# Deferring and tying the stores of the gated activation blocks in the first feed-forward pass (stage_p1)

A Trainium2 kernel in Tile, reviewed for correctness before it was run.

## The reference

~~~python
import math
import jax, jax.numpy as jnp
from jax import lax
import numpy as np
D_MODEL = 1024
BATCH = 1
SEQ = 2048
DEPTH = 1
D_MIX = D_MODEL
HEAD_DIM = 64
N_Q_HEADS = 8
N_KV_HEADS = 2
Q_PER_KV = N_Q_HEADS // N_KV_HEADS
D_ATTN = N_Q_HEADS * HEAD_DIM
D_CONV = D_MIX - D_ATTN
CONV_WIDTH = 31
WINDOW = 128
BLOCK = 128
N_BUCKETS = 32
MAX_EXACT = N_BUCKETS // 2
MAX_DISTANCE = 128
D_FF = int(math.ceil(8 * D_MODEL / 3 / 256) * 256)
EPS = 1e-6
D_Q = N_Q_HEADS * HEAD_DIM
D_KV = N_KV_HEADS * HEAD_DIM
D_IN = D_Q + 2 * D_KV + 2 * D_CONV
kernel_name = "hymba_conformer_swa_sink_hybrid"
def rms_norm(x, g):
    xf = x.astype(jnp.float32)
    y = xf * lax.rsqrt(jnp.mean(xf * xf, axis=-1, keepdims=True) + EPS)
    return (y * g.astype(jnp.float32)).astype(x.dtype)
def layer_norm(x, g, b):
    xf = x.astype(jnp.float32)
    mu = jnp.mean(xf, axis=-1, keepdims=True)
    var = jnp.mean(jnp.square(xf - mu), axis=-1, keepdims=True)
    y = (xf - mu) * lax.rsqrt(var + EPS)
    return (y * g.astype(jnp.float32) + b.astype(jnp.float32)).astype(x.dtype)
def t5_causal_bucket(dist):
    is_small = dist < MAX_EXACT
    d = jnp.maximum(dist, 1).astype(jnp.float32)
    large = MAX_EXACT + (jnp.log(d / MAX_EXACT) / math.log(MAX_DISTANCE / MAX_EXACT)
                         * (N_BUCKETS - MAX_EXACT)).astype(jnp.int32)
    large = jnp.minimum(large, N_BUCKETS - 1)
    return jnp.where(is_small, dist, large)
def conformer_conv(u, conv_dw, conv_dw_b, conv_ln_g, conv_ln_b, w_conv_pw):
    a, gate = jnp.split(u, 2, axis=-1)
    h = a * jax.nn.sigmoid(gate)
    h = lax.conv_general_dilated(
        h, conv_dw[:, None, :].astype(h.dtype), window_strides=(1,),
        padding=[(CONV_WIDTH - 1, 0)],
        dimension_numbers=("NWC", "WIO", "NWC"),
        feature_group_count=D_CONV) + conv_dw_b
    h = jax.nn.silu(layer_norm(h, conv_ln_g, conv_ln_b))
    return h @ w_conv_pw
def sliding_window_attention(q, k, v, attn_sinks, rel_bias):
    B, S = q.shape[0], q.shape[1]
    nb = S // BLOCK
    qb = q.reshape(B, nb, BLOCK, N_KV_HEADS, Q_PER_KV, HEAD_DIM)
    pad = ((0, 0), (BLOCK, 0), (0, 0), (0, 0))
    kp, vp = jnp.pad(k, pad), jnp.pad(v, pad)
    def band(t):
        prev = t[:, :S].reshape(B, nb, BLOCK, N_KV_HEADS, HEAD_DIM)
        cur = t[:, BLOCK:].reshape(B, nb, BLOCK, N_KV_HEADS, HEAD_DIM)
        return jnp.concatenate([prev, cur], axis=2)
    kb, vb = band(kp), band(vp)
    scale = 1.0 / math.sqrt(HEAD_DIM)
    s = jnp.einsum("bnqhgd,bnkhd->bnhgqk", qb, kb).astype(jnp.float32) * scale
    qi = jnp.arange(BLOCK)[:, None]
    kj = jnp.arange(2 * BLOCK)[None, :]
    dist = qi + BLOCK - kj
    in_band = (dist >= 0) & (dist < WINDOW)
    bucket = t5_causal_bucket(jnp.maximum(dist, 0))
    bias = rel_bias.astype(jnp.float32)[bucket]
    bias = jnp.transpose(bias, (2, 0, 1)).reshape(N_KV_HEADS, Q_PER_KV, BLOCK, 2 * BLOCK)
    blk = jnp.arange(nb)[:, None, None]
    valid = in_band[None] & ((blk > 0) | (kj[None] >= BLOCK))
    s = jnp.where(valid[None, :, None, None], s + bias, -jnp.inf)
    sink = attn_sinks.astype(jnp.float32).reshape(N_KV_HEADS, Q_PER_KV, 1, 1)
    m = jnp.maximum(jnp.max(s, axis=-1, keepdims=True), sink)
    p = jnp.exp(s - m)
    denom = jnp.sum(p, axis=-1, keepdims=True) + jnp.exp(sink - m)
    p = (p / denom).astype(v.dtype)
    o = jnp.einsum("bnhgqk,bnkhd->bnqhgd", p, vb)
    return o.reshape(B, S, N_Q_HEADS * HEAD_DIM)
def setup_inputs(seed: int = 0) -> dict:
    key = jax.random.key(seed)
    ks = jax.random.split(key, 20)
    f = jnp.float32
    nrm = lambda k, shp, sc: jax.random.normal(k, shp, f) * sc
    gain = lambda k, n: 1.0 + 0.05 * jax.random.normal(k, (n,), f)
    return {
        "x": jax.random.normal(ks[0], (BATCH, SEQ, D_MODEL), f),
        "mix_pre_g": gain(ks[1], D_MODEL),
        "mix_post_g": gain(ks[2], D_MODEL),
        "ffn_pre_g": gain(ks[3], D_MODEL),
        "ffn_post_g": gain(ks[4], D_MODEL),
        "w_in": nrm(ks[5], (D_MODEL, D_IN), D_MODEL ** -0.5),
        "conv_dw": nrm(ks[6], (CONV_WIDTH, D_CONV), CONV_WIDTH ** -0.5),
        "conv_dw_b": nrm(ks[7], (D_CONV,), 0.02),
        "conv_ln_g": gain(ks[8], D_CONV),
        "conv_ln_b": nrm(ks[9], (D_CONV,), 0.02),
        "w_conv_pw": nrm(ks[10], (D_CONV, D_CONV), D_CONV ** -0.5),
        "attn_sinks": nrm(ks[11], (N_Q_HEADS,), 0.5),
        "rel_bias": nrm(ks[12], (N_BUCKETS, N_Q_HEADS), 0.5),
        "w_out": nrm(ks[13], (D_MIX, D_MODEL), D_MIX ** -0.5),
        "w_gate": nrm(ks[14], (D_MODEL, D_FF), D_MODEL ** -0.5),
        "w_up": nrm(ks[15], (D_MODEL, D_FF), D_MODEL ** -0.5),
        "w_down": nrm(ks[16], (D_FF, D_MODEL), D_FF ** -0.5),
    }
def reference(x, mix_pre_g, mix_post_g, ffn_pre_g, ffn_post_g, w_in, conv_dw, conv_dw_b,
              conv_ln_g, conv_ln_b, w_conv_pw, attn_sinks, rel_bias, w_out,
              w_gate, w_up, w_down):
    B, S, _ = x.shape
    h = x
    for _layer in range(DEPTH):
        hn = rms_norm(h, mix_pre_g)
        proj = hn @ w_in
        q = proj[..., :D_Q].reshape(B, S, N_Q_HEADS, HEAD_DIM)
        k = proj[..., D_Q:D_Q + D_KV].reshape(B, S, N_KV_HEADS, HEAD_DIM)
        v = proj[..., D_Q + D_KV:D_Q + 2 * D_KV].reshape(B, S, N_KV_HEADS, HEAD_DIM)
        u = proj[..., D_Q + 2 * D_KV:]
        attn_out = sliding_window_attention(q, k, v, attn_sinks, rel_bias)
        conv_out = conformer_conv(u, conv_dw, conv_dw_b, conv_ln_g, conv_ln_b, w_conv_pw)
        mixed = jnp.concatenate([attn_out, conv_out], axis=-1) @ w_out
        h = h + rms_norm(mixed, mix_post_g)
        hn = rms_norm(h, ffn_pre_g)
        ff = (jax.nn.silu(hn @ w_gate) * (hn @ w_up)) @ w_down
        h = h + rms_norm(ff, ffn_post_g)
    return h
_drawn_inputs = setup_inputs
def setup_inputs(seed=0):
    import zlib
    import numpy as np
    out = dict(_drawn_inputs(seed))
    spreads = {}
    factors = {'conv_ln_b': 3.676, 'attn_sinks': 8.0}
    for name, (base, spread) in spreads.items():
        noise = np.random.default_rng([zlib.crc32(name.encode()), seed]).standard_normal(out[name].shape)
        drawn = base * np.exp(spread * noise) if base else spread * noise
        out[name] = __import__('jax').numpy.asarray(drawn.astype(out[name].dtype))
    for name, factor in factors.items():
        out[name] = (out[name] * factor).astype(out[name].dtype)
    return out
~~~

## The kernel before

This version passed the check below.

Parts that the change does not touch are left out, as marked.

~~~python
import math
from contextlib import ExitStack, contextmanager
import numpy as np
import concourse.bacc as bacc
import concourse.bass as bass
import concourse.tile as tile
from concourse import bass_utils, mybir
from concourse._compat import with_exitstack
from concourse.masks import make_identity
F32 = mybir.dt.float32
F32R = mybir.dt.float32r
BF16 = mybir.dt.bfloat16
I8 = mybir.dt.int8
I32 = mybir.dt.int32
AF = mybir.ActivationFunctionType
ALU = mybir.AluOpType
PSUM = bass.MemoryType.PSUM
DRAM = bass.MemoryType.DRAM
S = 2048
D = 1024
DFF = 2816
P = 128
T = 512
NT = S // T
KC = D // P
NF = DFF // P
TAPS = 31
HALO = TAPS - 1
EPS = 1e-6
AHEAD_OF_ALL = 1 << 20
NEG = -1e30
@with_exitstack
def layer_kernel(ctx, tc, x, xT, cols, rows, sinks, relb, onehot, w_in, w_pw, w_out, w_gate, w_up, w_down, out):
    nc = tc.nc
    ctx.enter_context(nc.allow_non_contiguous_dma(reason="broadcast and skewed constant loads"))
    cst = ctx.enter_context(tc.tile_pool(name="cst", bufs=1))
    sb = ctx.enter_context(tc.tile_pool(name="sb", bufs=1))
    ps = ctx.enter_context(tc.tile_pool(name="ps", bufs=1, space=PSUM))
    dr = ctx.enter_context(tc.tile_pool(name="dr", bufs=1, space=DRAM))
# ... lines 40 to 44 left out
    BUFS = dict(x=4, p=4, wx=1, gb=2, hl=8, ql=4, chl=6, mid=4, mb=3, fa=4, at=2, fc=5, glu=2, yt=1, raw=2, w=3, vd=1, kk=1, wz=2)
    def t_(tag, shape, dt=F32):
        return sb.tile(list(shape), dt, tag=tag, name=nm(tag), bufs=BUFS[tag])
# ... lines 48 to 55 left out
    def sm(n, dt=F32):
        kind = "A" if lab[0][0] == "G" else lab[0][0]
        return sb.tile([P, 8], dt, tag="sm" + kind, name=nm("sm"), bufs={"C": 8, "W": 4}.get(kind, 16))[:, 0:n]
    def bank(tag, bufs):
        return ps.tile([P, T], F32, tag=tag, name=nm(tag), bufs=bufs)
    mm = lambda: bank("mm", 4)
    tr = lambda: bank("tr", 3)
    ct = lambda: bank("ct", 1)
    act = nc.scalar.activation
    def square(x, width=D, **kw):
        act(t_("kk", (P, D), BF16)[:, 0:width], x, AF.Square, **kw)
    paced = [False]
    pace = {"main": None, "tied": None}
    def dve(op):
        def emit(*args, **kw):
# ... lines 71 to 73 left out
            elif pace["main"] is not None and pace["main"] is not pace["tied"]:
                tc.add_manual_dep(
# ... lines 76 to 79 left out
                )
                pace["tied"] = pace["main"]
            return r
        return emit
# ... lines 84 to 103 left out
    def behind(r, others):
        for x in others:
            if x is not None:
                tc.add_manual_dep(
# ... lines 108 to 111 left out
                )
    def tied(r):
        if lead_pe[0] is not None and lead_pe[0] is not r:
            after_first(lead_pe[0], r)
        return r
    later = []
    def defer(n, emit):
        later.append([n, emit])
    def run_later():
# ... lines 121 to 178 left out
    def after_first(first, r):
        tc.add_manual_dep(
# ... lines 181 to 192 left out
    lo_in = dr.tile([2 * KC - 2, 2, P, T], F32, name="lo_in")
    lo_out = dr.tile([2, KC, P, T], F32, name="lo_out")
    ident = cst.tile([P, P], F32, name="ident")
    make_identity(nc, ident)
    NCOL = cols.shape[1]
    colt = cst.tile([P, NCOL], F32, name="colt")
# ... lines 199 to 208 left out
    ones = cst.tile([P, 1], F32, name="ones")
# ... lines 210 to 218 left out
    lnh = cst.tile([P, 8], F32, name="lnh")
    vts(lnh, colt[:, 20:28], 0.5, None, ALU.mult)
    snk = cst.tile([P, 8], F32, name="snk")
    nc.sync.dma_start(snk, sinks.partition_broadcast(P))
    nsnk = cst.tile([P, 8], F32, name="nsnk")
    vts(nsnk, snk, -1.0, None, ALU.mult)
    mixT = dr.tile([KC, P, S], F32, name="mixT")
    h_scr = dr.tile([S, D], F32, name="h_scr")
    w_join = dr.tile([4, P, D], F32, name="w_join")
    neg = cst.tile([P, 1], F32, name="neg")
    nc.vector.memset(neg, NEG)
    upper = cst.tile([P, P], I8, name="upper")
# ... lines 231 to 237 left out
    glu_scr = dr.tile([4, P, S], F32, name="glu_scr")
    hn_scr = dr.tile([S, D], F32, name="hn_scr")
    y_scr = dr.tile([4, P, S], F32, name="y_scr")
    qs = {}
    started = set()
    def load_x(t):
        lab[0] = f"A{t}"
        xs = []
        for i in range(4):
            xt = f4("x", (P, 2, T))
            r = nc.sync.dma_start(xt, xT[2 * i : 2 * i + 2, :, t * T : (t + 1) * T].rearrange("c p t -> p c t"))
            if t == 1:
                tied(r)
            xs.append(xt)
        started.add(f"x{t}")
        return [xs]
    rn = {}
    def row_norms(ts, tag):
# ... lines 256 to 258 left out
        for i in range(n):
            xt = f4(tag)
            r0 = ts[0] * T + i * P
            tied(nc.sync.dma_start(xt, x[r0 : r0 + P]))
            square(xt, accum_out=ssq[:, i : i + 1])
        r = rsqrt(ssq, n, D)
# ... lines 265 to 298 left out
    def split_x(t, xs, rb, ks):
        lab[0] = f"A{t}"
        hn = []
        for k in ks:
# ... lines 303 to 307 left out
            else:
                r = stt(xk, xk, g_pre[:, k : k + 1], rb, ALU.mult, ALU.mult)
                if t == 2:
                    tied(r)
                act(hk[:, 0], xk, AF.Copy)
                vtt(hk[:, 1], xk, hk[:, 0].bitcast(F32), ALU.subtract)
            hn.append(hk)
        return hn
    def stage_a(t, hn, before_kv, hooks, post=None):
        L = f"A{t}"
# ... lines 318 to 416 left out
    def stage_b(t):
        L = f"B{t}"
# ... lines 419 to 547 left out
    def stage_taps(t):
        L = f"C{t}"
# ... lines 550 to 564 left out
    def stage_tail(t):
        L = f"C{t}"
# ... lines 567 to 592 left out
    def conv_tail(t, yt):
        L = f"C{t}"
# ... lines 595 to 625 left out
    def stage_join():
# ... lines 627 to 630 left out
        def load(i):
            if i < len(srcs):
                lab[0] = "J0"
                raws[i] = spare_tile() if i % 2 else f4("wx", (P, 2, T))
                tied(nc.sync.dma_start(raws[i], srcs[i]))
        load(0)
        load(1)
        yield JL
        right = []
        for k in range(4):
            for n in range(2):
                lab[0] = "J0"
                right.append(split_w(raws[k][:, n], "mid" if k < 2 else "chl", on_pool=False))
            yield JS
            load(k + 2)
# ... lines 646 to 662 left out
    def stage_x():
        lab[0] = "X0"
        rel = cst.tile([32, 8], F32, name="rel")
# ... lines 666 to 672 left out
        b_scr = dr.tile([8, 2 * P], F32, name="b_scr")
# ... lines 674 to 713 left out
    def weigh_row(acc, gb):
        for n in range(2):
            cs = slice(n * T, (n + 1) * T)
            tied(vtt(acc[:, cs], acc[:, cs], gb[n], ALU.mult))
    def stage_w(w, spill, G, atag, htag, mtag, bank_of, norm=None):
        L = f"W{w}"
# ... lines 720 to 762 left out
    w_tsum = dr.tile([4, 4, P, T], F32, name="w_tsum")
    lo_tsum = dr.tile([4, 4, P, T], F32, name="lo_tsum")
    OWN = {0: (0, 0), 1: (1, 0), 6: (1, 1)}
    SUM = {2: 1, 3: 2, 4: 3, 5: 0}
    def stage_wsums():
        for k in range(4):
            lab[0] = "W9"
            t, u = f4("wz", (P, 2, T)), f4("wz", (P, 2, T))
            for to, src in ((t, w_out[k]), (u, w_join[k])):
                tied(nc.sync.dma_start(to, src.rearrange("p (a b) -> p a b", a=2)))
            yield 5
            b11, b12, b21, b22 = t[:, 0], t[:, 1], u[:, 0], u[:, 1]
            for to, o, p_, q_ in ((0, b11, b12, b11), (2, b12, b22, b12), (1, b22, b22, b11), (3, b21, b21, b22)):
                lab[0] = "W9"
                vtt(o, p_, q_, ALU.subtract)
                nc.gpsimd.dma_start(w_tsum[to, k], o)
                yield 1
    def stage_ws(w, norm=None):
        L = f"W{w}"
        lab[0] = L
        if w == 2:
            acc = [f4("mid") for _ in range(4)]
        else:
            pair_ = t_("yt", (P, 4, 4 * P)).rearrange("p (a b) t -> p a (b t)", a=2)
# ... lines 787 to 888 left out
    def norm_w(w, spill, acc, mtag, gb):
        L = f"W{w}"
# ... lines 891 to 909 left out
        for s in range(4):
            lab[0] = L
            r0 = w * T + s * P
            if w > 1:
                for n in range(2):
                    cs = slice(n * T, (n + 1) * T)
                    tied(stt(acc[s][:, cs], acc[s][:, cs], r[:, s : s + 1], ahead[n], ALU.mult, ALU.add))
                if s < 3:
                    ahead = rows_in(s + 1)
# ... lines 919 to 922 left out
            if s == (2 if mtag == "fa" else 0):
                xt = f4("wx")
                nc.sync.dma_start(xt, x[r0 : r0 + P])
                tied(stt(acc[s], acc[s], r[:, s : s + 1], xt, ALU.mult, ALU.add))
            else:
                for n in range(2):
                    cs = slice(n * T, (n + 1) * T)
                    xt = f2(mtag if s == 1 or w > 1 else "fc" if w else "fa")
                    nc.sync.dma_start(xt, x[r0 : r0 + P, cs])
                    tied(stt(acc[s][:, cs], acc[s][:, cs], r[:, s : s + 1], xt, ALU.mult, ALU.add))
            nc.sync.dma_start(h_scr[r0 : r0 + P], acc[s])
            square(acc[s], accum_out=ssq2[:, s : s + 1])
# ... lines 935 to 959 left out
    OPTAG = {
        0: dict(B11=["x"] * 4, B21=["hl"] * 4, T1=["mb", "mb", "ql", "mid"], T2=["ql", "ql", "ql", "mid"],
                T3=["p", "p", "p", "mid"], T4=["yt", "yt", "p", "mid"], B22=["hl"] * 4),
        2: dict(B11=["ql"] * 4, B21=["mid"] * 4, T1=["hl"] * 4, T2=["hl"] * 4, T3=["x"] * 4,
                T4=["yt", "yt", "mb", "mb"], B22=["p"] * 4),
    }
    COLTAG = ["fc", "at", "fc", "at"]
# ... lines 967 to 984 left out
    def stage_h_plain(ws, ops, n, off):
        L = f"H{ws[0]}"
# ... lines 987 to 996 left out
    def stage_h_sums(ws, ops):
        L = f"H{ws[0]}"
# ... lines 999 to 1011 left out
            b = op_tile(ws, ops, "B22", k, spare)
            act(b[:, 0], b22, AF.Copy, scale=g2)
            yield 1.5
            lab[0] = L
            stt(r[:, 0], b12, g1, own[0], ALU.mult, ALU.subtract)
            stt(t[:, 0], b22, g2, r[:, 0], ALU.mult, ALU.subtract)
            stt(r[:, 1], b22, g2, r[:, 1], ALU.mult, ALU.subtract)
            stt(b[:, 1], b22, g2, b[:, 0].bitcast(F32), ALU.mult, ALU.subtract)
            vtt(t[:, 1], own[1], t[:, 0], ALU.subtract)
            yield 3
            for n, x in (("T1", r[:, 0]), ("T2", t[:, 0]), ("T3", r[:, 1]), ("T4", t[:, 1])):
                lab[0] = L
                o = op_tile(ws, ops, n, k, spare)
                act(o[:, 0], x, AF.Copy)
                lo(x, o, False)
                yield 0.8
    STEPS = [("A", "A11", "B11"), ("C", "S1", "T1"), ("B", "S2", "T2"), ("A", "A12", "B21"),
             ("B", "S3", "T3"), ("C", "S4", "B22"), ("B", "A22", "T4")]
    MATS = [(src, pr) for pr in range(NF // 2) for src in (w_gate, w_up)]
    def product(o, w, op, first):
        n = 0
        for k in range(4):
            ks = slice(k * P, (k + 1) * P)
            for a, b in ((0, 0), (0, 1), (1, 0)):
                mat(o, w[:, a, ks], op[k][:, b], start=first and n == 0, stop=n == 11, skip_group_check=not first)
                n += 1
    def stage_pre(ws, ops, mid, keep):
        PRE, two = PRES[ws[0]], TWO[ws[0]]
        L = f"F{ws[0]}"
        seq = [(m, half) for half in range(2) for m in range(two)]
        for m in range(two, PRE, 2):
            seq += [(m + j, half) for half in range(2) for j in range(2)]
        raws, wops, kept, seeded = {}, {}, {}, {}
        def load(q):
            if q < len(seq) and q % 2 == 0:
                lab[0] = L
                m, half = seq[q]
                raw = t_("raw", (P, 2, T))
                for j in range(2):
                    src, pr = MATS[m + j]
                    nc.sync.dma_start(raw[:, j], src[2 * pr][:, half * T : (half + 1) * T])
                raws[q] = raw
        def stored(q):
            return q == len(seq) or q < len(seq) and seq[q][1] and seq[q][0] < two
        def fetch(q):
            if stored(q):
                lab[0] = L
                kept[q] = f2("gb")
                nc.sync.dma_start(kept[q], keep[seq[q][0] if q < len(seq) else 0])
        def split(q):
            if q < len(seq) and q % 2 == 0:
                lab[0] = L
                wops[q], wops[q + 1] = split_pair(raws.pop(q))
        def seed(q):
            if q < len(seq) and stored(q):
                lab[0] = L
                seeded[seq[q][0]] = mm()
                act(seeded[seq[q][0]], kept.pop(q), AF.Copy)
        load(0)
        load(2)
        for q in range(3):
            split(q)
        for q, (m, half) in enumerate(seq):
            started.add(f"P{ws[0]}.{q}")
            bn = "B21" if half else "B11"
            if len(ops.get(bn, ())) < 4:
                lh.until(f"{bn}.{ws[0]}")
            split(q + 3)
            load(q + 4)
            if stored(q + 2) and not stored(q + 1):
                fetch(q + 2)
            seed(q + 1)
            fetch(q + 3)
            lab[0] = L
            o = seeded.pop(m) if half else mm()
            product(o, wops.pop(q), ops[bn], not half)
            if not half:
                u = f2("fa")
                act(u, o, AF.Copy)
                nc.scalar.dma_start(keep[m], u)
                if m >= two:
                    seeded[m] = mm()
                    act(seeded[m], o, AF.Copy)
            else:
                if MATS[m][0] is w_gate:
                    sg = f2("fa")
                    act(sg, o, AF.Silu)
                else:
                    vtt(sg, sg, o, ALU.mult)
                    nc.sync.dma_start(mid[0, MATS[m][1]], sg)
            yield 2.76
        early[ws[0]] = kept.pop(len(seq))
    early = {}
    def stage_p1(ws, ops, mid, keep):
        PRE = PRES[ws[0]]
        L = f"F{ws[0]}"
        raws = {}
        todo = []
        for m in range(len(MATS)):
            st = [1, 2, 4, 5, 6] if m < PRE else [0, 1, 3, 2, 4, 5, 6]
            todo += [(m, j, i, len(st)) for j, i in enumerate(st)]
        def loads(m):
            if m < len(MATS):
                lab[0] = L
                src, pr = MATS[m]
                r0 = t_("raw", (P, 2, T))
                nc.sync.dma_start(r0, src[2 * pr].rearrange("p (a b) -> p a b", a=2))
                r1 = t_("chl", (P, 2, T))
                nc.sync.dma_start(r1, src[2 * pr + 1].rearrange("p (a b) -> p a b", a=2))
                raws[m] = dict(A11=r0[:, 0], A12=r0[:, 1], A21=r1[:, 0], A22=r1[:, 1], A1=r0, A2=r1)
        def sums(m):
            if m < len(MATS):
                lab[0] = L
                r = raws[m]
                s12 = r["S12"] = t_("chl", (P, 2, T))
                r["S1"], r["S2"] = s12[:, 0], s12[:, 1]
                vtt(r["S1"], r["A21"], r["A22"], ALU.add)
                vtt(r["S2"], r["S1"], r["A11"], ALU.subtract)
                s34 = r["S34"] = t_("chl", (P, 2, T))
                r["S3"], r["S4"] = s34[:, 0], s34[:, 1]
                tt = vtt
                tt(r["S3"], r["A11"], r["A21"], ALU.subtract)
                tt(r["S4"], r["A12"], r["S2"], ALU.subtract)
        wops = {}
        kept = {}
        def split(q):
            if q < len(todo):
                m, j, i, n = todo[q]
                lab[0] = L
                if i in (0, 1, 4):
                    wops[m, i], wops[m, {0: 3, 1: 2, 4: 5}[i]] = split_pair(raws[m][{0: "A1", 1: "S12", 4: "S34"}[i]])
                elif i == 6:
                    (wops[m, i],) = split_pair(raws[m]["A2"][:, 1:2], n_=1)
        seeded = {}
        def fetch(m):
            if m < PRE:
                lab[0] = L
                kept[m] = f2("kk")
                nc.sync.dma_start(kept[m], keep[m])
        def seed(m):
            if m < PRE:
                lab[0] = L
                seeded[m] = mm()
                act(seeded[m], kept.pop(m), AF.Copy)
                fetch(m + 1)
        loads(0)
        sums(0)
        for q in range(AHEAD):
            split(q)
        loads(1)
        kept[0] = early.pop(ws[0])
        seed(0)
        sg = {}
        for q, (m, j, i, nst) in enumerate(todo):
            pre = m < PRE
            gate = MATS[m][0] is w_gate
            pr = MATS[m][1]
            run_later()
            split(q + AHEAD)
            lab[0] = L
            which, an, bn = STEPS[i]
            if len(ops.get(bn, ())) < 4:
                lh.until(f"S{ws[0]}")
                lab[0] = L
            if j == 0:
                bk = {}
                if not gate:
                    blocks = {}
                    if pre:
                        blocks[3] = f2("fa")
                        nc.sync.dma_start(blocks[3], mid[0, pr])
                if pre:
                    bk["B"] = seeded.pop(m)
            first = which not in bk
            if first:
                bk[which] = mm()
            o = bk[which]
            product(o, wops.pop((m, i)), ops[bn], first)
            if i == 0:
                bk["B"] = mm()
                act(bk["B"], o, AF.Copy)
            elif i == 1:
                y5 = f2("gb")
                act(y5, o, AF.Copy)
            elif i == 2:
                x2 = f2("at")
                act(x2, o, AF.Copy)
            else:
                v = {4: y5, 5: x2}.get(i, o)
                if v is not o:
                    vtt(v, v, o, ALU.add)
                if gate:
                    s = f2("fa")
                    act(s, v, AF.Silu)
                    sg[i] = s
                else:
                    s = sg.pop(i)
                    vtt(s, s, v, ALU.mult)
                    blocks[i] = s
                    if i in (3, 4, 6):
                        nc.sync.dma_start(mid[{3: 0, 4: 4, 6: 1}[i], pr], s)
                    if i == 5:
                        a11, a22, a21 = blocks[3], blocks[4], s
                        for to, o_, p_, op, q_ in ((5, a22, a21, ALU.add, a22), (3, a21, a11, ALU.subtract, a21),
                                                   (2, a11, a22, ALU.subtract, a11)):
                            vtt(o_, p_, q_, op)
                            defer(2, lambda a=mid[to, pr], o_=o_: tied(nc.sync.dma_start(a, o_)))
                    if i == 6:
                        vtt(s, s, blocks[3], ALU.subtract)
                        defer(2, lambda a=mid[6, pr], s=s: tied(nc.sync.dma_start(a, s)))
            if j == nst - 4:
                sums(m + 1)
            if j == nst - 2:
                seed(m + 1)
            if j == nst - 1:
                loads(m + 2)
            yield 2.76
        run_later()
        run_later()
    def stage_tsums(td):
        L = "G0"
        for pr in range(NF // 2):
            lab[0] = L
            wx = f4("wx", (P, 2, T))
            b = [wx[:, 0], wx[:, 1], f2("fc"), f2("fc")]
            for i, (f, n) in enumerate(((0, 0), (0, 1), (1, 0), (1, 1))):
                tied(nc.sync.dma_start(b[i], w_down[2 * pr + f, :, n * T : (n + 1) * T]))
            yield 5
            b11, b12, b21, b22 = b
            for to, o, p_, q_ in ((0, b11, b12, b11), (2, b12, b22, b12), (1, b22, b22, b11), (3, b21, b21, b22)):
                lab[0] = L
                vtt(o, p_, q_, ALU.subtract)
                nc.sync.dma_start(td[to, pr], o)
                yield 1
    def finish(L, gb, jobs, pool=True):
        lab[0] = L
        n_ = len(jobs)
        ssq = sm(4)
        for j, (rows_, halves) in enumerate(jobs):
            for n in range(2):
                square(halves[n], T, scale=D**-0.5, accum_out=ssq[:, 2 * n + j : 2 * n + j + 1])
                vtt(halves[n], halves[n], gb[n], ALU.mult)
            yield 2.0
            lab[0] = L
        vtt(ssq[:, 0:n_], ssq[:, 0:n_], ssq[:, 2 : 2 + n_], ALU.add)
        r = rsqrt(ssq[:, 0:n_], n_, 1, pool and L == "G0")
        for j, (rows_, halves) in enumerate(jobs):
            ht = f4("wx" if L == "G0" else "mid")
            nc.sync.dma_start(ht, h_scr[rows_])
            for n in range(2):
                cs = slice(n * T, (n + 1) * T)
                stt(halves[n], halves[n], r[:, j : j + 1], ht[:, cs], ALU.mult, ALU.add)
                nc.sync.dma_start(out[rows_, cs], halves[n])
            yield 2.0
            lab[0] = L
    def stage_p2(ws, am, td, last=False):
        L = f"G{ws[0]}"
        lab[0] = L
        npr = NF // 2
        banks = [mm() for _ in range(4)]
        steps = [(ty, pr) for ty in range(7) for pr in range(npr)]
        rawa, rawb, opsd = {}, {}, {}
        wide = []
        def source(ty, pr):
            if ty in (0, 1, 6):
                n = ty == 6
                return w_down[2 * pr + (ty > 0), :, n * T : (n + 1) * T]
            return td[{2: 1, 3: 2, 4: 3, 5: 0}[ty], pr]
        def load(i):
            if i < len(steps):
                lab[0] = L
                ty, pr = steps[i]
                if i < 8 and not last:
                    if i % 2 == 0:
                        ra = f4("x", (P, 2, T))
                        rawa[i], rawa[i + 1] = ra[:, 0], ra[:, 1]
                else:
                    rawa[i] = f2("fc" if last else "fa")
                nc.sync.dma_start(rawa[i], am[ty, pr])
                if pr % 2 == 0:
                    rb = t_("raw" if last else "mb", (P, 2, T))
                    for j in range(min(2, npr - pr)):
                        nc.sync.dma_start(rb[:, j], source(ty, pr + j))
                        rawb[i + j] = rb[:, j]
        def split(i):
            if i < len(steps):
                lab[0] = L
                if last and i < len(steps) - 4:
                    if not wide:
                        w = pair()
                        wide.extend([w[:, :, 1], w[:, :, 0]])
                    b = split_f(rawb[i], wide.pop())
                else:
                    b = split_f(rawb[i], hl("ql" if last else "hl"))
                lo(rawb.pop(i), b, False)
                a = split_f(rawa[i], hl("hl"))
                lo(rawa.pop(i), a, False)
                opsd[i] = a, b
        def chain(i, b, start, stop):
            a, w = opsd[i]
            ah, al = a[:, 0, ss(b)], a[:, 1, ss(b)]
            for z, (p_, q_) in enumerate(((ah, w[:, 0]), (ah, w[:, 1]), (al, w[:, 0]))):
                mat(banks[b], p_, q_, start=start and z == 0, stop=stop and z == 2, skip_group_check=True)
        kept = {}
        def home(name, tag, b):
            if (name, b // 2) not in kept:
                kept[name, b // 2] = f4(tag, (P, 2, T))
            return kept[name, b // 2][:, b % 2]
        def copy(b, o, src):
            if b % 2:
                act(o, src, AF.Copy)
            else:
                nc.vector.tensor_copy(o, src)
        sse = sm(4) if last else None
        gbs = []
        def rows_of(b, odd):
            r0 = ws[odd] * T + b * P
            return slice(r0, r0 + P)
        def scale_even(h):
            for b in (2 * h, 2 * h + 1):
                lab[0] = L
                c = home("c11", "x", b)
                square(c, T, scale=D**-0.5, accum_out=sse[:, b : b + 1])
                ptt(c, c, gbs[0], ALU.mult)
                yield 4.0
        def after(ty, b):
            lab[0] = L
            o = banks[b]
            if ty == 0:
                copy(b, home("u1", "p", b), o)
            elif ty == 1:
                nc.vector.tensor_copy(home("c11", "x", b), o)
                act(o, home("u1", "p", b), AF.Copy)
                if b % 2:
                    del kept["u1", b // 2]
            elif ty == 2:
                copy(b, home("x2", "p", b), o)
            elif ty == 3:
                vtt(home("p7", "x", b), o, home("x2", "p", b), ALU.subtract)
                if b == 3:
                    for n in range(2):
                        gbs.append(t_("glu", (P, 576))[:, 0:T])
                        nc.sync.dma_start(gbs[n], rows[1, n * T : (n + 1) * T].partition_broadcast(P))
                if b == 3 and last:
                    for h in range(2):
                        lf.add(f"Y{h}", scale_even(h))
            elif ty == 4:
                nc.vector.tensor_copy(home("c21", "p", b), o)
                act(o, home("x2", "p", b), AF.Copy)
                if b % 2:
                    del kept["x2", b // 2]
            elif ty == 5:
                c22 = home("p7", "x", b)
                vtt(c22, c22, o, ALU.add)
                if b % 2:
                    lf.add(f"O{ws[0]}.{b}", finish(L, gbs, [
                        (rows_of(j, 1), (home("c21", "p", j), home("p7", "x", j))) for j in (b - 1, b)], not last))
            elif not last:
                copy(b, home("c12", "p", b), o)
                if b % 2:
                    lf.add(f"E{ws[0]}.{b}", finish(L, gbs, [
                        (rows_of(j, 0), (home("c11", "x", j), home("c12", "p", j))) for j in (b - 1, b)], False))
        LAST = 6 if last else 0
        nn = len(steps) - LAST
        for i in range(3):
            load(i)
        split(0)
        split(1)
        for i in range(nn):
            ty, pr = steps[i]
            load(i + 3)
            if i + 2 < nn + (LAST > 0):
                split(i + 2)
            for b in range(4):
                lab[0] = L
                chain(i, b, ty == 0 and pr == 0, pr == npr - 1)
                if pr == npr - 1:
                    after(ty, b)
                yield 0.69
            del opsd[i]
        if not last:
            return
        for i in range(nn + 3, len(steps)):
            load(i)
        for i in range(nn + 1, len(steps)):
            split(i)
        hts = []
        for b in range(4):
            hts.append(f4("chl"))
            nc.sync.dma_start(hts[b], h_scr[rows_of(b, 0)])
        for b in range(4):
            lab[0] = L
            for i in range(nn, len(steps)):
                chain(i, b, False, i == len(steps) - 1)
            ssq = sm(1)
            square(banks[b], T, scale=D**-0.5, accum_out=ssq)
            g = f2("fa")
            vtt(g, banks[b], gbs[1], ALU.mult)
            yield 0.69 * LAST
            lab[0] = L
            r = rsqrt_one(ssq, sse[:, b : b + 1])
            c = home("c11", "x", b)
            for y, n in ((c, 0), (g, 1)):
                cs = slice(n * T, (n + 1) * T)
                stt(y, y, r, hts[b][:, cs], ALU.mult, ALU.add)
                nc.sync.dma_start(out[rows_of(b, 0), cs], y)
    clk = [0.0]
    def since(lane, name, dt):
        return name in lane.done and clk[0] >= lane.done[name] + dt
    class Lane:
        def __init__(self, rate, lag):
# ... lines 1423 to 1427 left out
            self.done = {}
            self.hold = lambda: False
        def add(self, name, gen, needs=None):
            self.items.append((name, gen, needs))
# ... lines 1432 to 1468 left out
    NWARM = 9
    FILL = (2, 1, 1, 1, 1, 0, 0, 0)
    CS = 10
    YC = 3
    YP = 1.5
    YL, YL2 = 12, 20
    RT = 0.36
    RP = 0.42
    NS = 12
    AHEAD = 3
    PRES = {0: 20, 2: 16}
    TWO = {0: 0, 2: 0}
    POOL_LO = ()
    PRE_S0, PRE_S2 = 22, 16
    H1, H2, H3, H4 = 0, 4, 7, 11
    NH = 16
    JL, JS = 10, 2
# ... lines 1486 to 1503 left out
    def mark(gen, name):
        for c in gen:
            yield c
            started.add(name)
    lb.add("X", stage_x(), lambda: "x1" in started)
    lw.add("W0", stage_w(0, False, 2, "chl", "hl", "fa", mm), lambda: "A3" in started and "J" in ld.done)
    TGA = [["hl"] * 8, ["mid"] * 4 + ["chl"] * 4, ["hl"] * 8, ["mid"] * 4 + ["hl"] * 4]
    xa = {}
# ... lines 1512 to 1515 left out
    for t in range(NT):
        lc.add(f"T{t}", stage_taps(t))
    ld.add("J", stage_join(), lambda: "A2" in started)
    for t in range(2):
        ld.add(f"C{t}", stage_tail(t), lambda t=t: since(lc, f"T{t}", CS))
    for t in range(NT):
        hooks = {}
        if t + 1 < NT:
# ... lines 1524 to 1544 left out
            else:
                hooks = {H1: h1, H2: h2, H3: h3, H4: h4}
        run(mark(stage_a(t, hn_a[t], (lambda: lb.until(f"B{t-1}")) if t else (lambda: None), hooks,
                         None if t else norm_x(0, x0, sum_squares(0, x0))), f"A{t}"))
        lb.add(f"B{t}", stage_b(t))
# ... lines 1550 to 1552 left out
    mids = [dr.tile([7, NF // 2, P, T], F32, name=f"mids{i}") for i in range(2)]
    hT = [dr.tile([KC, P, T], F32, name=f"hT{i}") for i in range(2)]
    td = dr.tile([4, NF // 2, P, T], F32, name="td")
    keeps = [dr.tile([PRES[2 * i], P, T], F32, name=f"keeps{i}") for i in range(2)]
    ws, ops = (0, 1), {}
    for n, off in (("B11", 0), ("B21", 4)):
        lh.add(n + ".0", stage_h_plain(ws, ops, n, off), lambda: since(lw, "W0", NH))
    run(stage_w(1, False, 2, "mid", "hl", "at", mm, norm=lambda g: lh.add("N1", g)))
    lc.hold = lambda: "S0" not in lh.done
    lh.add("S0", stage_h_sums(ws, ops), lambda: f"P0.{PRE_S0}" in started and "B3" in lb.done)
    lz.add("WS", stage_wsums(), lambda: "B3" in lb.done)
    run(stage_pre(ws, ops, mids[0], keeps[0]))
    lt.add("TS", stage_tsums(td))
    lk.add("C2", stage_tail(2), lambda: "WS" in lz.done and "T2" in lc.done)
    run(stage_p1(ws, ops, mids[0], keeps[0]))
    lt.until("TS")
# ... lines 1569 to 1571 left out
    ws, ops = (2, 3), {}
    lk.add("C3", stage_tail(3), lambda: "T3" in lc.done)
    def norm_2(g, ws=ws, ops=ops):
        lh.add("N2", g)
        lh.add("B21.2", stage_h_plain(ws, ops, "B21", 4), lambda: since(lh, "N2", NS))
    lw.add("W2", stage_ws(2, norm=norm_2), lambda: "C2" in lk.done)
    lw.add("W3", stage_ws(3, norm=lambda g: lh.add("N3", g)), lambda: "C3" in lk.done)
    lw.add("B11.2", stage_h_plain(ws, ops, "B11", 0), lambda: "N2" in lh.done)
    run(stage_p2((0, 1), mids[0], td))
    lw.until("B11.2")
    lh.add("S2", stage_h_sums(ws, ops), lambda: f"P2.{PRE_S2}" in started)
    run(stage_pre(ws, ops, mids[1], keeps[1]))
    lf.until("E0.3")
# ... lines 1585 to 1595 left out
def kernel(x, mix_pre_g, mix_post_g, ffn_pre_g, ffn_post_g, w_in, conv_dw, conv_dw_b,
           conv_ln_g, conv_ln_b, w_conv_pw, attn_sinks, rel_bias, w_out,
           w_gate, w_up, w_down):
    f = lambda a: np.asarray(a)
    cc = np.ascontiguousarray
    col = lambda a, n: f(a).reshape(n, P).T
    cols = cc(np.concatenate([
        col(mix_pre_g, 8), col(ffn_pre_g, 8), col(conv_dw_b, 4), col(conv_ln_g, 4), col(conv_ln_b, 4),
# ... lines 1604 to 1609 left out
    units += [512 + ar, 640 + ar]
    pair = lambda i: np.concatenate([64 * i + np.arange(64), 64 * (4 + i) + np.arange(64)])
    units += [pair(i) for i in range(4)]
    wi = f(w_in)[:, np.concatenate(units)]
# ... lines 1614 to 1634 left out
    aps = [nc.dram_tensor(n, a.shape, F32, kind="ExternalInput").ap() for n, a in args]
    out = nc.dram_tensor("out", (S, D), F32, kind="ExternalOutput").ap()
# ... lines 1637 to 1642 left out
~~~

## The change

The first feed-forward pass writes the gated activation blocks and their Winograd sums to the DRAM tile `mid`, which the down projection reads later. The change moves the plain block stores off the point of production. Each is queued with `defer(1, ...)` and issued on a later trip, tied to the leading PE instruction as the sum stores already are. The three sum stores of step 5 move one trip further back, so that stores are spread out behind the matmuls.

~~~diff
--- before.py
+++ after.py
@@ -1208,15 +1208,15 @@
                     s = sg.pop(i)
                     vtt(s, s, v, ALU.mult)
                     blocks[i] = s
                     if i in (3, 4, 6):
-                        nc.sync.dma_start(mid[{3: 0, 4: 4, 6: 1}[i], pr], s)
+                        defer(1, lambda a=mid[{3: 0, 4: 4, 6: 1}[i], pr], s=s: tied(nc.sync.dma_start(a, s)))
                     if i == 5:
                         a11, a22, a21 = blocks[3], blocks[4], s
                         for to, o_, p_, op, q_ in ((5, a22, a21, ALU.add, a22), (3, a21, a11, ALU.subtract, a21),
                                                    (2, a11, a22, ALU.subtract, a11)):
                             vtt(o_, p_, q_, op)
-                            defer(2, lambda a=mid[to, pr], o_=o_: tied(nc.sync.dma_start(a, o_)))
+                            defer(3, lambda a=mid[to, pr], o_=o_: tied(nc.sync.dma_start(a, o_)))
                     if i == 6:
                         vtt(s, s, blocks[3], ALU.subtract)
                         defer(2, lambda a=mid[6, pr], s=s: tied(nc.sync.dma_start(a, s)))
             if j == nst - 4:
~~~

## The check

The check is the build for the chip, then a run in the instruction-level simulator with its race detector on. The run must end, and the outputs must be finite and agree with the reference within bounds. The ways it can end:

A. it passes
B. a data race: two accesses to the same memory (SBUF, PSUM or DRAM) that nothing orders, a PSUM bank conflict among them
C. a semaphore race: a wait that different increments can meet, or an increment or clear that is not ordered with a wait and can change what the wait sees
D. deadlock or hang: instructions wait on each other for ever, whether the build finds the cycle, the simulator stops, or the run times out
E. NaN or inf turns up in an output or on the way
F. wrong values: finite, but they differ from the reference by more than the check allows
G. a read of memory that was never written or still holds another tile's data, or an access out of bounds
H. the build refuses the kernel: no space, an operand or instruction that the hardware rules do not allow, or a check of the builder such as low-precision accumulation
I. the chip stops the program with an error

## The review, before the run

**When a deferred store is issued.** `run_later()` runs at the top of each trip and twice after the loop. The old code queued `defer(2, ...)` on the very last trip and had only those two closing calls to flush it. So a count of n means the n-th following call where no item queued earlier is still waiting, and in steps 3 and 4 `defer(1)` issues at the top of the next trip.

**Step 3 (mid[0]).** It is queued at i=3 and issued at the top of the i=2 trip. `blocks[3]` is first overwritten at i=5, so the store reads the right bytes. In pre trips i=3 is absent and `blocks[3]` is loaded, not stored.

**Step 4 (mid[4]).** It is queued at i=4 and issued at the top of the i=5 trip. Only later in that trip does `vtt(a22, a21, a22, ADD)` overwrite the tile. The trace order is store then overwrite, and Tile adds the WAR wait. Safe by exactly one trip.

**Step 6 (mid[1]).** This is the place that deserves the least trust.
- The branch `if i in (3, 4, 6)` now only queues the store with `s=s`, which captures the tile and not its contents.
- In the same trip `if i == 6: vtt(s, s, blocks[3], ALU.subtract)` is emitted at once, in place on that tile.
- The queued store is traced on a later call, after the `vtt`. Tile orders by trace, so the DMA waits for the subtraction and copies its result.
- Previously the DMA was traced first, and the subtraction waited for it.

**What mid[1] then holds.** After step 5:
- a22 = A21+A22
- a21 = A11−A21
- a11 = A21+A22−A11

Step 6 makes s = A12−(A21+A22−A11), which is correct for mid[6]. mid[1] should be A12 but gets the same tile, so mid[1] equals mid[6]. Both step lists end in 6, so this hits every up matrix: 11 values of pr in each of the two groups.

**Effect.** `stage_p2` type 1 reads `am[1, pr]` against `w_down[2 * pr + 1, :, 0:T]` to form A12·B21 inside c11. The error is −(A21+A22−A11)·B21 over all pr, as large as the term itself. The bank is then reseeded from `u1`, so the other quadrants' sums stay clean. c11 covers the first 512 columns of token blocks 0 and 2. Its squares also enter the row norm, so columns 512–1023 of those rows are misscaled. The RMS norm keeps the feed-forward term at order 1, so the error is far above any tolerance. All values stay finite.

**Slots of "fa" (4).** A gate/up pair uses four tiles, one of them loaded in pre trips. The step-5 stores with count 3 issue at the i=6 trip +1, next j=0 +2, next j=1 +3. The step-6 stores issue by j=1 too. The next gate's first `f2("fa")` comes at j=2 in both step lists. No store is traced after the allocation that needs its slot, so no deadlock is visible.

**Flush at the end.** Step 5 of the last matrix gets one call at the i=6 trip and two after the loop, which makes three. Every `mid` entry is written before `stage_p2` is traced, so there is no unwritten read.

**Ties.** `tied` adds an edge from an already emitted PE instruction, as in the existing deferred stores. No cycle appears.

**Races.** The two late DMAs only read s and write different `mid` slices. `mid` is a Tile DRAM tile, so reads in `stage_p2` wait on the stores. No semaphore is written by hand.

**PSUM, shapes, dtypes.** Banks, accumulation flags and access patterns are unchanged.

Chances: A 2%, B 1%, C 0%, D 2%, E 0%, F 94%, G 1%, H 0%, I 0%.

Forecast: F

## The result

The version gave wrong values.

~~~text
output 0 (1, 2048, 1024): relative error 2.852e-01 (under 2e-2 is asked for); farthest at (0, 1388, 40): 6.852020263671875 for 1.8786169290542603
~~~

## Why

**The fault.** In the `else` branch for up matrices, step 6 used to store the product block before changing it. The changed line now only queues that store:

`defer(1, lambda a=mid[{3: 0, 4: 4, 6: 1}[i], pr], s=s: tied(nc.sync.dma_start(a, s)))`

Further down in the same trip comes `vtt(s, s, blocks[3], ALU.subtract)`, which overwrites `s` in place. The default argument `s=s` binds the tile, not the values in it. No `run_later()` stands between the two lines, so the DMA is traced after the subtraction whatever the count in `defer` is. Tile orders accesses as they are traced. It makes the DMA wait for the subtraction, which is a correct order for the program as written, so nothing is there for the race detector to report.

**The arithmetic.** At step 5 the three `vtt` calls turn `blocks[4]` into A21+A22, `s` into A11−A21 and `blocks[3]` into S2 = A21+A22−A11. Step 6 then makes its own tile S4 = A12−S2. `mid[6]` is meant to hold S4 and `mid[1]` is meant to hold A12. After the change both receive S4.

In `stage_p2`, type 1 multiplies `am[1, pr]` by `w_down[2 * pr + 1, :, 0:T]`. The home `c11` therefore holds A11·B11 + (A12−S2)·B21, an error of −S2·B21 summed over 11 values of `pr`. The line `act(o, home("u1", "p", b), AF.Copy)` reseeds the bank afterwards, so the other three quadrants keep their sums. The squares of `c11` also enter the row norm, so the other half of those rows is misscaled.

**The message.** By this account the directly wrong quadrant is columns 0–511 of the even token block in each pair. The farthest element is (0, 1388, 40). With `ws = (2, 3)`, `rows_of(b, 0)` starts at 1024 + 128·b, so token 1388 lies in b = 2 of that even block, and column 40 lies in its first half. The relative error of 2.852e-01 is about fourteen times the bound.

**Repair.** None is shown. The smallest one (not run) leaves steps 3 and 4 deferred and puts the old store back for step 6, ahead of the subtraction:

```
if i in (3, 4):
    defer(1, lambda a=mid[{3: 0, 4: 4}[i], pr], s=s: tied(nc.sync.dma_start(a, s)))
if i == 6:
    nc.sync.dma_start(mid[1, pr], s)
    vtt(s, s, blocks[3], ALU.subtract)
    defer(2, lambda a=mid[6, pr], s=s: tied(nc.sync.dma_start(a, s)))
```

The store is then traced before the overwrite, and the subtraction waits for it. By the traced order that should cure the fault, because `mid[1]` receives A12 again. Lowering the count in `defer` would not help, since the subtraction is traced in the same trip.

The move from `defer(2, ...)` to `defer(3, ...)` at step 5 has no part in this fault. Those tiles are not written again before the stores are traced. The `tied` calls add order but cannot change which values are stored.

**Not settled.** The body of `run_later` is left out. That the step 4 store is traced before `vtt(o_, p_, q_, op)` overwrites its tile rests on reading `defer(1)` as the next call. A second error in `mid[4]` would land in the odd block, and one farthest point cannot exclude it. No run of the repair, or of the changed lines separately, is shown.

## On a chip

The fault would do the same harm on a chip: the store waits for the subtraction, so `mid[1]` holds A12−S2 and the output is wrong with no error raised. This rests on the order of the lines in the code; no chip run is shown.

## The review in hindsight

The review was right in letter and in cause. The deciding step was to take the three indices of `if i in (3, 4, 6)` one by one and ask when each tile is next written. For steps 3 and 4 the next write comes in a later trip. For step 6 it is the `vtt` in the same trip. Noting that the lambda "captures the tile and not its contents" and that "Tile orders by trace" settled it as wrong values and ruled out a race.

It also followed `mid[1]` into type 1 of `stage_p2` and predicted the first 512 columns of token blocks 0 and 2. The reported point (0, 1388, 40) lies there.

One statement is firmer than its support. "So a count of n means the n-th following call" is inferred from the two closing calls, as the body of `run_later` is left out. The verdict that step 4 is "Safe by exactly one trip" hangs on it. The step 6 finding does not.

## What to carry to other kernels

When a store or any other read is moved later in the emitted code, list every write to its source tile, in place or not, between the old place and the new one, for each case that shares the line. A closure keeps a reference to the tile, so a deferred copy takes whatever was last traced into it before the copy itself is traced. Automatic dependency tracking keeps the traced order and cannot know that the order itself is wrong, so a race detector may stay silent and the fault may first show in the comparison with the reference.
